# A change to a kernel

A Trainium2 kernel in raw Bass. Each change is traced through the code before it is run; then its result is given, and at the end why.

## The inputs

From the reference program:

~~~python
D_MODEL = 1024
BATCH = 1
SEQ = 512
DEPTH = 1
CHUNK = 64
Q_BLOCK = 128
POOL_WIDTH = D_MODEL // 2
POOL_WINDOWS = (2, 4, 8, 16)
N_POOL_GROUPS = len(POOL_WINDOWS)
POOL_GROUP = POOL_WIDTH // N_POOL_GROUPS
SB_HEAD_DIM = 64
SB_HEADS = (D_MODEL // 2) // SB_HEAD_DIM
SB_WIDTH = SB_HEADS * SB_HEAD_DIM
IN_WIDTH = POOL_WIDTH + 3 * SB_WIDTH
N_BRANCHES = 2
D_FF = 4 * D_MODEL
RMS_EPS = 1e-6
DEPTH_2 = 2
MIX_WIDTH = D_MODEL
MLA_HEADS = 8
MLA_NOPE_DIM = 64
MLA_ROPE_DIM = 32
MLA_V_DIM = 64
MLA_Q_LORA = 384
MLA_KV_LORA = 256
MLA_WIDTH = MLA_HEADS * MLA_V_DIM
ROPE_THETA = 10000.0
CONV_CH = MIX_WIDTH - MLA_WIDTH
CONV_GROUPS = 8
CONV_K = 31
IN_COLS = MLA_Q_LORA + MLA_KV_LORA + MLA_ROPE_DIM + 2 * CONV_CH
D_FF_2 = 2816
FFN_CONV_K = 3
EPS = 1e-6
_drawn_inputs = setup_inputs
def setup_inputs(seed=0):
    out = dict(first_inputs(seed))
    for name, value in second_inputs(seed + 1).items():
        if name != "x":
            out[name + "_2"] = value
    return out
def setup_inputs(seed=0):
    import zlib
    import numpy as np
    out = dict(_drawn_inputs(seed))
    spreads = {}
    factors = {'g_pre_mix': 2.958,
     'pool_scale': 4.649,
     'b_gate': 8.0,
     'g_post_mix': 3.762,
     'g_pre_mlp': 4.089,
     'g_post_mlp': 4.772,
     'g_mix_2': 8.0,
     'g_q_2': 8.0,
     'g_kv_2': 8.0,
     'b_dw_conv_2': 7.993,
     'g_conv_ln_2': 32.679,
     'b_conv_ln_2': 29.356,
     'g_ffn_2': 7.875,
     'b_dw_ffn_2': 8.0,
     'g_final_2': 7.784}
    for name, (base, spread) in spreads.items():
        noise = np.random.default_rng([zlib.crc32(name.encode()), seed]).standard_normal(out[name].shape)
        drawn = base * np.exp(spread * noise) if base else spread * noise
        out[name] = __import__('jax').numpy.asarray(drawn.astype(out[name].dtype))
    for name, factor in factors.items():
        out[name] = (out[name] * factor).astype(out[name].dtype)
    return out
~~~

## The kernel

This version passes the check below. Parts that the changes do not touch are left out, as marked.

~~~python
from contextlib import ExitStack
import concourse.bass as bass
from concourse import mybir
P = 128
D = 1024
S = 512
KT = D // P
HALF_TILES = KT // 2
TT = S // P
EPS = 1e-6
SLOTS = 4
CW = 512
HALF = D // 2
HT = HALF // P
# ... lines 15 to 32 left out
QT, KVT = QL // P, KVL // P
# ... lines 34 to 55 left out
C_PRE, C_PSC, C_BG, C_POST, C_PMLP, C_QMLP = 0, 8, 12, 28, 36, 44
N_ROWS1 = 52
L_MIX, L_GQ, L_GKV, L_BDW, L_GLN, L_BLN, L_FFN, L_BFF = 0, 8, 11, 13, 17, 21, 25, 33
N_ROWS2 = 77
L_TAP, L_FTAP = 128, 256
# ... lines 61 to 67 left out
N_OUT = N_PB1 + HT
N_UP = N_OUT + 2 * KT
N_DOWN = N_UP + F1G * KT
N_END1 = N_DOWN + 2 * F1T
# ... lines 72 to 138 left out
def two_blocks(nc, x, g_pre_mix, w_in, w_pool_mix, pool_scale, w_br_pool, w_br_sb, w_gate, b_gate,
# ... lines 140 to 142 left out
    with ExitStack() as ctx:
        def sb(name, shape, dt=F32):
            return ctx.enter_context(nc.sbuf_tensor(name, shape, dt))
        def sem(name):
            return ctx.enter_context(nc.semaphore(name))
# ... lines 148 to 166 left out
        x_t = sb("x_t", [P, KT, S])
        h_hi = sb("h_hi", [P, KT, S], F32R)
        h_lo = sb("h_lo", [P, KT, S], F32R)
        w_raw = sb("w_raw", [P, SLOTS, CW])
        w_hi = sb("w_hi", [P, SLOTS, CW], F32R)
        w_lo = sb("w_lo", [P, SLOTS, CW], F32R)
# ... lines 173 to 178 left out
        ones = sb("ones", [P, P])
        tri = sb("tri", [P, 2, P], F32R)
        cols1 = sb("cols1", [P, N_ROWS1])
        cols_all = sb("cols_all", [P, DEPTH2, N_COLS2])
        later = sb("later", [P, 2 * P])[:, :]
        consts = sb("consts", [P, 4 + LEFT])
        trig = sb("trig", [P, S])
        with nc.sbuf_tensor("sq_r", [P, 4, S], F32R) as sq_r:
            pass
        sq = sb("sq", [P, 4, S])
        tri_f = sq[:, 3, 0:2 * P].rearrange("p (a n) -> p a n", a=2)
        ssum = sb("ssum", [P, S])
        var = sb("var", [P, S])
        rs0 = sb("rs0", [P, S])
        rs1 = sb("rs1", [P, S])
# ... lines 194 to 199 stand in the diff
        ang, turns, pos_f = trig[:, :], arena[:, 10, :], arena[:, 11, :]
        rows1 = arena[0:N_ROWS1, 14, 0:P]
        rows2 = ssum[0:N_ROWS2, 0:DEPTH2 * P].rearrange("p (l n) -> p l n", l=DEPTH2)
        rows_tap = [rs0[:, 0:P], rs1[:, 0:P]]
        rows_turn = [rs0[:, P:2 * P], rs1[:, P:2 * P]]
        rows_ftap = [r[0:2 * F2T, 0:3 * P].rearrange("p (k n) -> p k n", k=3) for r in (var, rstd[:, 0, :])]
        arena_flat = arena[:, :, :].rearrange("p a n -> p (a n)")
# ... lines 207 to 219 left out
        mixg = arena[:, 0:8, :]
        xinc = arena[:, 8:12, :]
# ... lines 222 to 231 left out
        as_hi, as_lo = split[:, 0:4, :], split[:, 4:8, :]
# ... lines 233 to 263 left out
        bank_a = ctx.enter_context(nc.psum_tensor("bank_a", [P, 4, S], F32))
        bank_b = ctx.enter_context(nc.psum_tensor("bank_b", [P, 4, S], F32))
        sets = (bank_a, bank_b)
# ... lines 267 to 294 left out
        w_used = sem("w_used")
# ... lines 296 to 306 left out
        cols_made = sem("cols_made")
        cols_out = sem("cols_out")
        sq_ready = sem("sq_ready")
        sq_added = sem("sq_added")
        stat_ready = sem("stat_ready")
        var_ready = sem("var_ready")
        ln_ready = sem("ln_ready")
# ... lines 314 to 319 stand in the diff
        stage_ready = sem("stage_ready")
        u_out = sem("u_out")
        v_out = sem("v_out")
        vt_made = sem("vt_made")
        z_ready = sem("z_ready")
        soft_step = sem("soft_step")
# ... lines 326 to 352 left out
        xinc_ready = sem("xinc_ready")
        x_new = sem("x_new")
        x_new1 = sem("x_new1")
        xg_round = sem("xg_round")
        xg_ready = sem("xg_ready")
# ... lines 358 to 412 left out
        def _(sp_):
# ... lines 414 to 474 left out
            for l in range(DEPTH2):
# ... lines 476 to 488 left out
                for k in range(KT):
                    n = M_KV + k
                    slot = slot_of(n)
# ... lines 492 to 513 left out
                for i in range(PAIRS):
# ... lines 515 to 517 left out
                    slot = slot_of(n)[:, 0:2 * P].rearrange("p (k h c) -> p k h c", k=KVT, h=2)
# ... lines 519 to 522 left out
                    for k in range(QT):
                        n = M_PAIR + i * SLOTS + 1 + k
                        slot = slot_of(n)[:, 0:2 * P]
# ... lines 526 to 552 left out
        def _(pool):
# ... lines 554 to 589 left out
            def pool_group(g):
# ... lines 591 to 596 left out
                src, d, turn = u_pad[:, g, :], 1, 0
                while d < w:
# ... lines 599 to 602 left out
                    src, d, turn = dst, 2 * d, turn + 1
# ... lines 604 to 615 left out
            for l in range(DEPTH2):
# ... lines 617 to 634 left out
                pool.wait_ge(stat_ready, was["stat_ready"] + 4)
                add_squares(KT, sq0 + KT + KVT + QT + HT, added0 + KT + KVT + QT + HT - 4, was["stat_ready"] + 4)
        @block.scalar
        def _(act):
            def split1(n, i=0, per=0):
                s = n % SLOTS
                act.wait_ge(w_land[s], i * (16 * per // SLOTS) + landed1(n))
                if n >= SLOTS:
                    act.wait_ge(w_used, i * per + (n - SLOTS + 1))
                nc.scalar.activation(w_hi[:, s, :], w_raw[:, s, :], ACT.Copy).then_inc(w_round, 1)
            def rsqrt_guess(number):
                act.wait_ge(var_ready, number)
# ... lines 647 to 655 stand in the diff
                nc.scalar.activation(tok[:, 3, c], tok[:, 2, c], ACT.Ln).then_inc(tok_guess, 1)
                act.wait_ge(tok_guess, 2 * number + 1)
                nc.scalar.activation(tok[:, 4, c], tok[:, 3, c], ACT.Exp, scale=-0.5).then_inc(tok_guess, 1)
            at_row = 0
            for vec in (g_pre_mix, pool_scale, b_gate, g_post_mix, g_pre_mlp, g_post_mlp):
                rows = vec.shape[0] // P
                act.dma_start(rows1[at_row:at_row + rows, :],
# ... lines 663 to 668 left out
            def input_guess(pair):
                c = slice(2 * pair, 2 * pair + 2)
                act.wait_ge(in_step, 4 * pair + 1)
                nc.scalar.activation(tok[:, 3, c], tok[:, 2, c], ACT.Ln).then_inc(in_guess, 1)
                act.wait_ge(in_guess, 2 * pair + 1)
                nc.scalar.activation(tok[:, 4, c], tok[:, 3, c], ACT.Exp, scale=-0.5).then_inc(in_guess, 1)
# ... lines 675 to 681 left out
            for f in range(5, KT):
                nc.scalar.activation(x_t[:, f, :], bank_a[:, f - 4, :], ACT.Copy).then_inc(xt_out, 1)
            def input_hi(f, banks):
                nc.scalar.activation(h_hi[:, f, :], banks[:, f % 4, :], ACT.Copy,
                                     scale=cols1[:, C_PRE + f:C_PRE + f + 1]).then_inc(h_round, 1)
# ... lines 687 to 697 left out
            def put_out(kind, i, b):
# ... lines 699 to 703 left out
                else:
                    for j in range(2):
                        t = 2 * i + j
                        nc.scalar.activation(gates[:, t, :], bank_b[:, b + j, :], ACT.Identity,
                                             bias=cols1[:, C_BG + t:C_BG + t + 1]).then_inc(gate_out, 1)
# ... lines 709 to 784 left out
            act.wait_ge(w_used, N_MIX + 1)
            for g in range(HT):
                nc.scalar.activation(h_hi[:, HT + g, :], bank_b[:, g, :], ACT.Copy,
                                     scale=cols1[:, C_PSC + g:C_PSC + g + 1]).then_inc(y_round, 1)
# ... lines 789 to 796 left out
            def merge_hi(half):
                for j in range(4):
                    act.wait_ge(merge_ready, 4 * half + j + 1)
                    nc.scalar.activation(h_hi[:, 4 * half + j, :], merged[:, j % 2, :], ACT.Copy).then_inc(merge_round, 1)
            for k in range(HT):
                split1(N_SB1 + k)
            merge_hi(0)
            for k in range(HT):
                split1(N_PB1 + k)
            for k in range(HT):
                split1(N_OUT + k)
            act.wait_ge(w_used, N_PB1 + HT)
            merge_hi(1)
# ... lines 810 to 824 stand in the diff
                                     scale=cols1[:, C_PMLP + f:C_PMLP + f + 1]).then_inc(xg_round, 1)
                square(x_t[:, f, :], f, KT, KT - 1)
                if f >= 4:
                    split1(N_UP + f)
            def up1_out(g, i=0, gper=0):
                set_ = sets[g % 2]
                act.wait_ge(w_used, i * (gper * KT) + (N_UP + g * KT + KT))
# ... lines 832 to 836 left out
                split1(N_UP + SLOTS + (1 + g) * KT, i, gper * KT)
# ... lines 838 to 852 left out
            def act_split(acts, k, first=0, i=0):
                act.wait_ge(a_ready, i * 4 + (first + k + 1))
                nc.scalar.activation(as_hi[:, k % 4, :], acts[:, i * 4 + k, :], ACT.Copy).then_inc(as_round, 1)
            for k in range(4):
                act_split(act1, k)
            for k in range(4, KT):
                split1(N_UP + SLOTS + (F1G - 1) * KT + k)
            up1_out(F1G - 1)
            def act_pair(split_, acts, n, k, first=0, i=0):
                for two in range(2):
                    split_(n + 2 * two, i, 8)
                    split_(n + 2 * two + 1, i, 8)
                    act_split(acts, k + two, first, i)
            with act.Fori(0, F1T // 4 - 1) as i:
                for two in range(2):
                    act_pair(split1, act1, N_DOWN + 8 + 4 * two, 4 + 2 * two, 0, i)
            def split_layer(l, n, i=0, per=0):
                s, c = (first_chunk(l) + n) % SLOTS, width2(n)
# ... lines 871 to 881 stand in the diff
                sq0, added0, norm0 = was["sq_ready"], was["sq_added"], was["var_ready"]
                def split2(n, i=0, per=0):
                    split_layer(l, n, i, per)
                for f in range(KT):
                    if l == 0:
                        act.wait_ge(x_new1, KT + f + 1)
                    else:
                        act.wait_ge(x_new, was["x_new"] - KT + f + 1)
                    nc.scalar.activation(h_hi[:, f, :], x_t[:, f, :], ACT.Copy,
                                         scale=cols_all[:, l, L_MIX + f:L_MIX + f + 1]).then_inc(xg_round, 1)
                    square(x_t[:, f, :], f, sq0, added0)
# ... lines 893 to 936 left out
                def base(j):
                    act.wait_ge(diag_used, was[diag_used.name] + (j + 1) * GROUPS)
                    nc.scalar.activation(conv[:, j, :], conv_banks[j], ACT.Identity,
                                         bias=cols_all[:, l, L_BDW + j:L_BDW + j + 1]).then_inc(conv_ready, 1)
                act.wait_ge(w_used, was[w_used.name] + M_Q + KT)
                for t in range(QT):
                    nc.scalar.activation(lat_hi[:, t, :], bank_b[:, t, :], ACT.Copy,
                                         scale=cols_all[:, l, L_GQ + t:L_GQ + t + 1]).then_inc(lat_round, 1)
# ... lines 945 to 977 left out
                for g in range(BLOCKS + TURN_LAG + 1):
                    i, m = g // (2 * TT), g % (2 * TT)
                    n = g - EXP_LAG
                    if 0 <= n < BLOCKS:
# ... lines 982 to 985 left out
                        nc.scalar.activation(prob[:, b, :], s_banks[n % 2], ACT.Exp,
                                             bias=soft[:, 1, b:b + 1], accum_out=soft[:, 2, b:b + 1]).then_inc(p_exp, 1)
# ... lines 988 to 1022 left out
                for j in range(HT):
                    act.wait_ge(ln_out, was[ln_out.name] + j + 1)
                    nc.scalar.activation(un[:, j, :], conv[:, j, :], ACT.Silu, scale=cols_all[:, l, L_GLN + j:L_GLN + j + 1],
                                         bias=cols_all[:, l, L_BLN + j:L_BLN + j + 1]).then_inc(silu_ready, 1)
# ... lines 1027 to 1032 left out
                def input_hi(turn):
                    f = UP_ORDER[turn]
                    act.wait_ge(x_new, was["x_new"] + turn + 1)
                    nc.scalar.activation(h_hi[:, f, :], x_t[:, f, :], ACT.Copy,
                                         scale=cols_all[:, l, L_FFN + f:L_FFN + f + 1]).then_inc(xg_round, 1)
# ... lines 1038 to 1051 left out
                def mid_and_silu(g, i=0, gper=0):
                    if g:
                        act.wait_ge(a_ready, was[a_ready.name] + i * (2 * gper) + 2 * g)
                    for j in range(4):
                        tile = i * (2 * gper) + (2 * g + j % 2 + F2T * (j // 2))
                        act.wait_ge(z_out, was[z_out.name] + i * (4 * gper) + (4 * g + j + 1))
                        nc.scalar.activation(cz[:, j, :], zp[:, j, 1:1 + S], ACT.Identity,
                                             scale=cols_all[:, l, bass.ds(tile + (L_FTAP + 2 * F2T), 1)],
                                             bias=cols_all[:, l, bass.ds(tile + L_BFF, 1)]).then_inc(z_mid, 1)
# ... lines 1061 to 1093 left out
            for pair in range(2):
                for t in range(2 * pair, 2 * pair + 2):
                    act.wait_ge(yt_made, t + 1)
                    for half in range(2):
                        nc.scalar.activation(y_sq[:, 2 * t + half, :], y_bank(t, half), ACT.Square,
                                             accum_out=tok[:, half, t:t + 1]).then_inc(tok_sq, 1)
                tokens_guess(pair, slice(2 * pair, 2 * pair + 2))
        @block.vector
        def _(dve):
            def tt(out_, a, b, op):
                return nc.vector.tensor_tensor(out_, a, b, op)
            def stt(out_, a, s, b, op0, op1):
                return nc.vector.scalar_tensor_tensor(out=out_, in0=a, scalar=s, in1=b, op0=op0, op1=op1)
            def rest(out_, full, hi):
                return tt(out_, full, hi.bitcast(F32), ALU.subtract)
            def split_lo(n, c=CW, i=0, per=0):
# ... lines 1110 to 1118 stand in the diff
                stt(rs0[:, :], rs0[:, :], -0.5, var[:, :], ALU.mult, ALU.mult).then_inc(newton, 1)
                dve.wait_ge(newton, 2 * number)
                stt(rstd[:, slot, :], rs0[:, :], 1.5, rs1[:, :], ALU.add, ALU.mult).then_inc(rstd_ready, 1)
            def rstd_into(number, bank, width, beside=None):
                dve.wait_ge(stat_ready, number)
                nc.vector.tensor_scalar(var[:, :], bank, 1.0 / width, EPS, ALU.mult, ALU.add).then_inc(var_ready, 1)
                if beside is not None:
                    beside()
                dve.wait_ge(guess_ready, number)
                tt(rs0[:, :], rs1[:, :], rs1[:, :], ALU.mult).then_inc(newton, 1)
                dve.wait_ge(newton, 2 * number - 1)
                stt(rs0[:, :], rs0[:, :], -0.5, var[:, :], ALU.mult, ALU.mult).then_inc(newton, 1)
                dve.wait_ge(newton, 2 * number)
                stt(rstd[:, 0, :], rs0[:, :], 1.5, rs1[:, :], ALU.add, ALU.mult).then_inc(rstd_ready, 1)
                dve.wait_ge(rstd_ready, number)
            def add_square(t, before_sq, before_add, before_stat):
                if t == 0:
                    return
                dve.wait_ge(sq_ready, before_sq + t + 1)
                if t == 1 and before_stat:
                    dve.wait_ge(stat_ready, before_stat)
                if t > 1:
                    dve.wait_ge(sq_added, before_add + t - 1)
                tt(ssum[:, :], sq[:, 0, :] if t == 1 else ssum[:, :], sq[:, t % 4, :], ALU.add).then_inc(sq_added, 1)
            def tokens_var(number, c):
                tt(tok[:, 2, c], tok[:, 0, c], tok[:, 1, c], ALU.add).then_inc(tok_step, 1)
                dve.wait_ge(tok_step, 5 * number + 1)
                nc.vector.tensor_scalar(tok[:, 2, c], tok[:, 2, c], 1.0 / D, EPS, ALU.mult, ALU.add).then_inc(tok_step, 1)
            def tokens_rstd(number, c):
                dve.wait_ge(tok_guess, 2 * number + 2)
                tt(tok[:, 5, c], tok[:, 4, c], tok[:, 4, c], ALU.mult).then_inc(tok_step, 1)
                dve.wait_ge(tok_step, 5 * number + 3)
                stt(tok[:, 5, c], tok[:, 5, c], -0.5, tok[:, 2, c], ALU.mult, ALU.mult).then_inc(tok_step, 1)
                dve.wait_ge(tok_step, 5 * number + 4)
                stt(tok[:, 6, c], tok[:, 5, c], 1.5, tok[:, 4, c], ALU.add, ALU.mult).then_inc(tok_step, 1)
                dve.wait_ge(tok_step, 5 * number + 5)
            def input_var(pair):
                c = slice(2 * pair, 2 * pair + 2)
                dve.wait_ge(tok_sq, 2 * pair + 2)
                nc.vector.tensor_scalar(tok[:, 2, c], tok[:, 0, c], 1.0 / D, EPS, ALU.mult, ALU.add).then_inc(in_step, 1)
            def input_rstd(pair):
                c = slice(2 * pair, 2 * pair + 2)
                dve.wait_ge(in_guess, 2 * pair + 2)
                tt(tok[:, 5, c], tok[:, 4, c], tok[:, 4, c], ALU.mult).then_inc(in_step, 1)
                dve.wait_ge(in_step, 4 * pair + 2)
                stt(tok[:, 5, c], tok[:, 5, c], -0.5, tok[:, 2, c], ALU.mult, ALU.mult).then_inc(in_step, 1)
                dve.wait_ge(in_step, 4 * pair + 3)
                stt(tok[:, 6, c], tok[:, 5, c], 1.5, tok[:, 4, c], ALU.add, ALU.mult).then_inc(in_step, 1)
                dve.wait_ge(in_step, 4 * pair + 4)
# ... lines 1168 to 1173 stand in the diff
            nc.vector.tensor_copy(cols1[:, :], bank_b[:, 0, 0:N_ROWS1]).then_inc(cols_out, 1)
            input_var(0)
            input_rstd(0)
            first_normed(0)
            first_normed(1)
            input_var(1)
            input_rstd(1)
# ... lines 1181 to 1183 left out
            nc.vector.tensor_copy(x_t[:, 4, :], bank_a[:, 0, :]).then_inc(xt_out_b, 1)
            split_lo(0)
            def first_lo(f, banks):
                dve.wait_ge(h_round, f + 1)
                stt(h_lo[:, f, :], banks[:, f % 4, :], cols1[:, C_PRE + f:C_PRE + f + 1],
                    h_hi[:, f, :].bitcast(F32), ALU.mult, ALU.subtract).then_inc(h_ready, 1)
# ... lines 1190 to 1299 left out
            for n in range(DEPTH2):
                dve.wait_ge(cols_made, n + 2)
                bank, cols = bank_b[:, n, :], cols_all[:, n, :]
                nc.vector.tensor_copy(cols[:, 0:N_ROWS2], bank[:, 0:N_ROWS2]).then_inc(cols_out, 1)
                nc.vector.tensor_copy(cols[:, L_TAP:L_FTAP], bank[:, L_TAP:L_FTAP]).then_inc(cols_out, 1)
                nc.vector.tensor_copy(cols[:, L_FTAP:N_COLS2], bank[:, L_FTAP:N_COLS2]).then_inc(cols_out, 1)
            for k in range(1, HT):
                split_lo(N_PB0 + k)
            def attention_gated(half):
                dve.wait_ge(w_used, (N_SB0, N_SB1)[half] + HT)
                dve.wait_ge(gate_ready, (1, 3)[half])
                for j in range(4):
                    tt(t_sb[:, j, :], bank_a[:, j, :], gates[:, 8 + 4 * half + j, :], ALU.mult).then_inc(sb_out, 1)
            def merge(half):
                dve.wait_ge(w_used, (N_PB0, N_PB1)[half] + HT)
                dve.wait_ge(gate_ready, (2, 4)[half])
                for j in range(5):
                    if j < 4:
                        tt(t_pb[:, j % 2, :], bank_b[:, j, :], gates[:, 4 * half + j, :], ALU.mult).then_inc(pb_out, 1)
                    if j >= 1:
                        dve.wait_ge(merge_round, 4 * half + j)
                        rest(h_lo[:, 4 * half + j - 1, :], merged[:, (j - 1) % 2, :],
                             h_hi[:, 4 * half + j - 1, :]).then_inc(merge_split, 1)
                    if j < 4:
                        dve.wait_ge(pb_out, 4 * half + j + 1)
                        dve.wait_ge(sb_out, 4 * half + j + 1)
                        tt(merged[:, j % 2, :], t_pb[:, j % 2, :], t_sb[:, j, :], ALU.add).then_inc(merge_ready, 1)
            attention_gated(0)
            for k in range(HT):
                split_lo(N_SB1 + k)
            merge(0)
            for k in range(HT):
                split_lo(N_PB1 + k)
            dve.wait_ge(trig_sin, 1)
            nc.vector.tensor_scalar(trig[ND:P, :], trig[ND:P, :], consts[ND:P, 3:4], MLA_SCALE, ALU.mult, ALU.mult).then_inc(trig_step, 1)
            nc.vector.memset(trig[0:ND, :], MLA_SCALE).then_inc(trig_step, 1)
            attention_gated(1)
            for k in range(HT):
                split_lo(N_OUT + k)
# ... lines 1339 to 1374 stand in the diff
                for j in range(4):
                    t = 4 * g + j
                    if j == 1:
                        split_lo(N_UP + SLOTS + (1 + g) * KT, CW, i, gper * KT)
                    dve.wait_ge(relu_sq, i * (4 * gper) + (t + 1))
                    tt(act1[:, i * (4 * gper) + t, :], relu[:, j, :], r2, ALU.mult).then_inc(a_ready, 1)
                for k in range(1, 4):
                    split_lo(N_UP + SLOTS + (1 + g) * KT + k, CW, i, gper * KT)
            for k in range(4, KT):
                split_lo(N_UP + SLOTS + k)
            rstd_of(2, bank_b[:, 3, :], 0)
            dve.wait_ge(rstd_ready, 2)
            tt(r2, rstd[:, 0, :], rstd[:, 0, :], ALU.mult).then_inc(r2_ready, 1)
# ... lines 1388 to 1394 left out
            def act_lo(acts, k, first=0, i=0):
                dve.wait_ge(as_round, i * 4 + (first + k + 1))
                rest(as_lo[:, k % 4, :], acts[:, i * 4 + k, :], as_hi[:, k % 4, :]).then_inc(as_ready, 1)
            def lo_pair(acts, n, k, first=0, i=0):
                for two in range(2):
                    split_lo(n + 2 * two, CW, i, 8)
                    split_lo(n + 2 * two + 1, CW, i, 8)
                    act_lo(acts, k + two, first, i)
            for k in range(4):
                act_lo(act1, k)
            for k in range(4, KT):
                split_lo(N_UP + SLOTS + (F1G - 1) * KT + k)
            up1_act(F1G - 1)
# ... lines 1408 to 1418 stand in the diff
                if e >= 3:
                    split_lo(N_END1 + e)
            x_update(1, 1, cols_all[:, 0, L_MIX:L_MIX + KT], input_split)
            for l in range(DEPTH2):
                was = before(l)
                m0, sq0, added0, norm0 = first_chunk(l), was["sq_ready"], was["sq_added"], was["var_ready"]
                def input_lo(f, number, col):
                    dve.wait_ge(xg_round, was["xg_round"] + number)
                    stt(h_lo[:, f, :], x_t[:, f, :], cols_all[:, l, col + f:col + f + 1], h_hi[:, f, :].bitcast(F32),
                        ALU.mult, ALU.subtract).then_inc(xg_ready, 1)
                def x_add(f, set_):
                    tt(x_t[:, f, :], x_t[:, f, :], set_[:, f % 4, :], ALU.add).then_inc(x_new, 1)
                if l > 0:
                    dve.wait_ge(w_used, m0 - 2)
                    for f in range(KT + 1):
                        if f == 4:
                            dve.wait_ge(w_used, m0)
# ... lines 1436 to 1450 left out
                def projected(dst, bank):
                    tt(dst, bank, norm, ALU.mult).then_inc(proj_out, 1)
# ... lines 1453 to 1660 left out
            for f in range(KT):
                if f == 4:
                    dve.wait_ge(w_used, first_chunk(DEPTH2))
                tt(x_t[:, f, :], x_t[:, f, :], sets[f // 4][:, f % 4, :], ALU.add).then_inc(x_new, 1)
# ... lines 1665 to 1676 left out
        def _(pe):
            def use(n, i=0, per=0):
                pe.wait_ge(w_split, i * per + (n + 1))
                return n % SLOTS
            def mm3(out_, a_hi, a_lo, b_hi, b_lo, start, stop, loose=False):
                nc.tensor.matmul(out_, a_hi, b_hi, start=start, stop=False, skip_group_check=loose)
                nc.tensor.matmul(out_, a_hi, b_lo, start=False, stop=False, skip_group_check=loose)
                return nc.tensor.matmul(out_, a_lo, b_hi, start=False, stop=stop, skip_group_check=loose)
            def wide(set_, s, b_hi, b_lo, start, stop, tiles=4, late=None):
                order = list(range(tiles))
                if late is not None:
                    order.remove(late[0])
                    order.append(late[0])
                for j in order:
                    if late is not None and j == late[0]:
                        pe.wait_ge(late[1], late[2])
                    c = slice(j * P, j * P + P)
                    last = mm3(set_[:, j, :], w_hi[:, s, c], w_lo[:, s, c], b_hi, b_lo, start, stop)
                last.then_inc(w_used, 1)
# ... lines 1696 to 1707 stand in the diff
                for f in range(4):
                    last = nc.tensor.transpose(bank_a[:, f, t * P:t * P + P], x_in[t][:, 1, f * P:f * P + P], ident[:, :])
                last.then_inc(xt_made, 1)
            def normed(half, t):
                pe.wait_ge((xn_first, xn_second)[half], t + 1)
                for f in range(4):
                    last = nc.tensor.transpose(sets[1 - half][:, f, t * P:t * P + P], x_norm[:, t, half, f * P:f * P + P], ident[:, :])
                last.then_inc(ht_made, 1)
# ... lines 1716 to 1727 left out
            def fill(n):
# ... lines 1729 to 1740 left out
                for r in range(2):
# ... lines 1742 to 1744 left out
                    for j in range(2):
                        c = slice(r * 2 * P + j * P, r * 2 * P + j * P + P)
                        last = mm3(banks[:, j, :], w_hi[:, s, c], w_lo[:, s, c], h_hi[:, k, :], h_lo[:, k, :], k == 0, k == KT - 1)
# ... lines 1748 to 1758 left out
            def log_sums(g):
# ... lines 1760 to 1763 left out
                for kb2 in range(kb, TT):
                    off, n = L_OFF[kb2], S - Q0[kb2]
                    z0 = Q0[kb2] - Q0[kb]
                    for part in (l_hi, l_lo):
                        last = nc.tensor.matmul(bank_a[:, g % 2, z0:z0 + n], tri[:, 0 if kb2 == kb else 1, :],
# ... lines 1769 to 1782 left out
            def turn_values(i, b):
                pe.wait_ge(v_out, i + 1)
                for j in range(TT):
                    c = slice(j * P, j * P + P)
                    last = nc.tensor.transpose(bank_b[:, b + 1, c], v_f[:, c], ident[:, :])
# ... lines 1788 to 1807 left out
            for g in range(HT):
# ... lines 1809 to 1811 left out
                last = mm3(bank_b[:, g, :], w_hi[:, s, c], w_lo[:, s, c], pool_hi[:, g, :], pool_lo[:, g, :], True, True)
# ... lines 1813 to 1815 left out
            for t in range(TT):
                for f in range(4):
                    last = nc.tensor.transpose(bank_a[:, f, t * P:t * P + P], x_in[t][:, 0, f * P:f * P + P], ident[:, :])
            last.then_inc(xt_late, 1)
            for k in range(HT):
                if k == 2:
# ... lines 1822 to 1824 left out
                    for n in range(DEPTH2):
                        bank = bank_b[:, n, :]
                        nc.tensor.transpose(bank[:, 0:N_ROWS2], rows2[:, n, :], ident[0:N_ROWS2, 0:N_ROWS2])
                        nc.tensor.transpose(bank[:, L_TAP:L_FTAP], rows_turn[n], ident[:, :])
                        for tap in range(3):
                            c = L_FTAP + tap * 2 * F2T
                            last = nc.tensor.transpose(bank[:, c:c + 2 * F2T], rows_ftap[n][:, tap, :],
                                                       ident[0:2 * F2T, 0:2 * F2T])
                        last.then_inc(cols_made, 1)
# ... lines 1834 to 1839 left out
            for k in range(HT):
                s = use(N_PB0 + k)
                wide(bank_b, s, h_hi[:, HT + k, :], h_lo[:, HT + k, :], k == 0, k == HT - 1)
            pe.wait_ge(sb_out, 4)
            for k in range(HT):
                s = use(N_SB1 + k)
                wide(bank_a, s, o_hi[:, k, :], o_lo[:, k, :], k == 0, k == HT - 1)
            pe.wait_ge(pb_out, 4)
            for k in range(HT):
                s = use(N_PB1 + k)
# ... lines 1850 to 1862 stand in the diff
                    if g == 0:
# ... lines 1864 to 1869 stand in the diff
            with pe.Fori(0, F1G // 2 - 1) as i:
                up1(bank_b, 1, i, 2, (3, var_ready, 2))
                pe.wait_ge(relu_out, i * 8 + 4)
                up1(bank_a, 2, i, 2)
# ... lines 1874 to 1887 stand in the diff
                pe.wait_ge(as_ready, as_before + 1)
                wide(bank_a, s, as_hi[:, 0, :], as_lo[:, 0, :], True, False)
                s = use(n + 1)
                pe.wait_ge(as_ready, as_before + 2)
                wide(bank_a, s, as_hi[:, 1, :], as_lo[:, 1, :], False, False)
                pe.wait_ge(out_of_set, emptied + 4)
                for k in range(2):
                    s = use(n + 2 + k)
                    wide(bank_b, s, as_hi[:, k, :], as_lo[:, k, :], k == 0, False)
                looped = (pairs - 2) // 2
                with pe.Fori(0, looped) as i:
                    for p in range(1, 3):
                        down_pair(n, p, False, False, as_before, i)
# ... lines 1901 to 1907 stand in the diff
                def project(set_, n0, tiles, late=None):
                    for k in range(KT):
                        s = use(m0 + n0 + k)
                        pe.wait_ge(xg_ready, was[xg_ready.name] + k + 1)
                        wide(set_, s, h_hi[:, k, :], h_lo[:, k, :], k == 0, k == KT - 1, tiles, late if k == 0 else None)
                if l > 0:
# ... lines 1914 to 1919 left out
                def conv_taps(j, groups):
                    for r in groups:
# ... lines 1922 to 1924 left out
                        for c in range(4):
                            rows = slice(c * LANES, c * LANES + LANES)
                            last = nc.tensor.matmul(conv_banks[j][rows, :], diag[:, r, rows],
                                                    stacks[j % 2][:, c, SHIFTS * r:SHIFTS * r + S],
                                                    start=r == 0, stop=r == GROUPS - 1)
                        last.then_inc(diag_used, 1)
                pe.wait_ge(proj_out, was[proj_out.name] + 4)
                for k in range(KT):
                    s = use(m0 + M_KV + k)
                    for j in range(KVT + 1):
                        c = slice(j * P, j * P + P) if j < KVT else slice(KV_COLS - P, KV_COLS)
                        last = mm3(bank_a[:, j, :], w_hi[:, s, c], w_lo[:, s, c], h_hi[:, k, :], h_lo[:, k, :],
                                   k == 0, k == KT - 1)
                    last.then_inc(w_used, 1)
# ... lines 1939 to 1947 left out
                for kk in range(KVT):
                    s = use(m0 + M_V + kk)
                    for t in range(TT):
                        c = slice(t * P, t * P + P)
                        last = mm3(bank_a[:, t, :], lat_hi[:, QT + kk, c], lat_lo[:, QT + kk, c], w_hi[:, s, :], w_lo[:, s, :],
# ... lines 1953 to 1956 left out
                def queries(i, k):
                    s = use(m0 + M_PAIR + i * SLOTS + 1 + k)
                    pe.wait_ge(lat_ready, was[lat_ready.name] + KVT + k + 1)
                    for hd in range(2):
                        c = slice(hd * P, hd * P + P)
                        last = mm3(q_bank(i, hd), w_hi[:, s, c], w_lo[:, s, c], lat_hi[:, k, :], lat_lo[:, k, :],
                                   k == 0, k == QT - 1)
                    last.then_inc(w_used, 1)
                def keys(i):
                    s = use(m0 + M_PAIR + i * SLOTS)
                    for kk in range(KVT):
                        c = slice(kk * P, kk * P + P)
                        last = mm3(k_bank(i), w_hi[:, s, c], w_lo[:, s, c], lat_hi[:, QT + kk, :], lat_lo[:, QT + kk, :],
# ... lines 1970 to 1988 left out
                def transposed(g):
# ... lines 1990 to 1994 left out
                    for kb in range(TT):
                        c = slice(kb * P, kb * P + P)
                        last = nc.tensor.transpose(bank_a[:, g % 2, c], prob[:, g % TT, c], ident[:, :])
                    last.then_inc(pt_made, 1)
                def values2(j):
# ... lines 2000 to 2008 left out
                    for kb in range(TT):
                        for hd in range(2):
                            rows = slice(hd * ND, hd * ND + ND)
                            last = nc.tensor.matmul(bank_b[rows, i % 2, c], vv[:, kb, i, rows],
# ... lines 2013 to 2015 left out
                def beside(i, m):
                    if m == 2 * TT - 1 and i + 2 < PAIRS:
                        pe.wait_ge(q_made, was[q_made.name] + 2 * i + 4)
                        keys(i + 2)
                    elif 2 <= m < 2 + QT and i + 1 < PAIRS:
                        if m == 2:
                            pe.wait_ge(qk_ready, was[qk_ready.name] + (i + 1) * 4 + 2)
                            if i == 0:
                                pe.wait_ge(conv_ready, was[conv_ready.name] + 2)
                        queries(i + 1, m - 2)
                pe.wait_ge(vv_ready, was[vv_ready.name] + TT)
                conv_taps(0, range(GROUPS))
                def conv_mean():
                    pe.wait_ge(q_made, was[q_made.name] + 2 * PAIRS)
                    for j in range(HT):
                        pe.wait_ge(conv_ready, was[conv_ready.name] + j + 1)
                        last = nc.tensor.matmul(bank_b[:, 3, :], ones[:, :], conv[:, j, :], start=j == 0, stop=j == HT - 1)
# ... lines 2033 to 2124 left out
~~~

## The check

Each version is built for the chip and then run in the instruction-level simulator with its race detector on. The run must end, and the outputs must be finite and agree with the reference within bounds. A version can fail by a data race, a semaphore race, a deadlock, NaN or inf, wrong values, a read of memory that it has not written, or a refusal by the build. The simulator fills memory that was never written with NaN and refuses most reads of bytes that still belong to an earlier tile. The race detector takes semaphore waits and drains, with what follows from them, as order. Queue order serves between TensorE's matmuls and transposes, except in the row-tile case below; on another engine it does not order a compute instruction's write after an earlier compute instruction's read, whatever the distance. It also counts as data races, when nothing orders them, two engines on one PSUM bank and 32-partition quadrant, reads included; two matmuls from different row tiles of one tiling mode into one bank and quadrant; and two Pool instructions in which different Q7 cores both read or both write the same 16 partitions, the cores being counted from each operand's start partition. A wait on an engine's compute instruction covers its earlier compute instructions. Most reads of SBUF or PSUM bytes last written under another tensor's name are refused, padding included.

## Change 1, to the kernel above

~~~diff
--- before.py
+++ after.py
@@ -194,6 +194,7 @@
         rstd = sb("rstd", [P, 2, S])
         tok = sb("tok", [P, 8, TT])
         soft = sb("soft", [P, 4, 4])
+        eps_col = sb("eps_col", [P, 1])
         x_in = [x_first[:, t::KT + HALF_TILES, :] for t in range(TT)]
         x_norm = arena[:, 20:28, :].rearrange("p (t a) n -> p t a n", t=TT)
         pos_i = arena[:, 8, :].bitcast(I32)
@@ -314,6 +315,8 @@
         guess_ready = sem("guess_ready")
         newton = sem("newton")
         rstd_ready = sem("rstd_ready")
+        post_made = sem("post_made")
+        eps_set = sem("eps_set")
         h_round = sem("h_round")
         h_ready = sem("h_ready")
         stage_round = sem("stage_round")
@@ -647,9 +650,9 @@
                 nc.scalar.activation(rs0[:, :], var[:, :], ACT.Ln).then_inc(ln_ready, 1)
                 act.wait_ge(ln_ready, number)
                 nc.scalar.activation(rs1[:, :], rs0[:, :], ACT.Exp, scale=-0.5).then_inc(guess_ready, 1)
-            def square(src, t, before_sq, before_add, on_pe=False):
+            def square(src, t, before_sq, before_add):
                 if t >= 4:
-                    act.wait_ge(sq_added, before_add + (t - 3 if on_pe else max(t - 4, 1)))
+                    act.wait_ge(sq_added, before_add + max(t - 4, 1))
                 nc.scalar.activation(sq[:, t % 4, :], src, ACT.Square).then_inc(sq_ready, 1)
             def tokens_guess(number, c):
                 act.wait_ge(tok_step, 5 * number + 2)
@@ -810,15 +813,27 @@
             for k in range(N_OUT + SLOTS, N_OUT + KT + SLOTS):
                 split1(k)
             nc.scalar.preload_act_table_set(LN_EXP)
-            def post_squares(last_chunk, tiles, before_sq, before_add):
-                act.wait_ge(w_used, last_chunk + 1)
+            def post_squares(tiles, number, last_chunk, before_sq, before_add):
                 for f in tiles:
-                    square(sets[f // 4][:, f % 4, :], f, before_sq, before_add, True)
-            post_squares(N_OUT + KT - 1, range(4), 0, 0)
-            for k in range(N_OUT + KT + SLOTS, N_UP + SLOTS):
+                    if f >= 4 and f < KT - 1:
+                        act.wait_ge(post_made, 3 * number + f - 3)
+                    else:
+                        act.wait_ge(w_used, last_chunk + 1)
+                    square(sets[f // 4][:, f % 4, :], f, before_sq, before_add)
+            def post_guess(number):
+                act.wait_ge(stat_ready, number)
+                if number == 1:
+                    act.wait_ge(eps_set, 1)
+                nc.scalar.activation(rs0[:, :], bank_a[:, 0, :], ACT.Ln, scale=1.0 / D, bias=eps_col[:, :]).then_inc(ln_ready, 1)
+                act.wait_ge(ln_ready, number)
+                nc.scalar.activation(rs1[:, :], rs0[:, :], ACT.Exp, scale=-0.5).then_inc(guess_ready, 1)
+            post_squares(range(4), 0, N_OUT + KT - 1, 0, 0)
+            for k in range(N_OUT + KT + SLOTS, N_UP + 2):
                 split1(k)
-            post_squares(N_UP - 1, range(4, 8), 0, 0)
-            rsqrt_guess(1)
+            post_squares(range(4, KT), 0, N_UP - 1, 0, 0)
+            split1(N_UP + 2)
+            post_guess(1)
+            split1(N_UP + 3)
             for f in range(KT):
                 act.wait_ge(x_new1, f + 1)
                 nc.scalar.activation(h_hi[:, f, :], x_t[:, f, :], ACT.Copy,
@@ -871,11 +886,12 @@
                 act.wait_ge(w_land[s], i * (16 * pieces2(n) * per // SLOTS) + landed2(l, n))
                 act.wait_ge(w_used, i * per + (first_chunk(l) + n - SLOTS + 1))
                 nc.scalar.activation(w_hi[:, s, 0:c], w_raw[:, s, 0:c], ACT.Copy).then_inc(w_round, 1)
-            post_squares(N_END1 - 3, range(4), 2 * KT, 2 * (KT - 1))
-            for n in range(3):
+            post_squares(range(4), 1, N_END1 - 3, 2 * KT, 2 * (KT - 1))
+            for n in range(2):
                 split_layer(0, n)
-            post_squares(N_END1 - 1, range(4, 8), 2 * KT, 2 * (KT - 1))
-            rsqrt_guess(3)
+            post_squares(range(4, KT), 1, N_END1 - 1, 2 * KT, 2 * (KT - 1))
+            split_layer(0, 2)
+            post_guess(3)
             act.wait_ge(cols_out, 1 + 3 * DEPTH2)
             for l in range(DEPTH2):
                 was = before(l)
@@ -1110,9 +1126,11 @@
                 s = n % SLOTS
                 dve.wait_ge(w_round, i * per + (n + 1))
                 rest(w_lo[:, s, 0:c], w_raw[:, s, 0:c], w_hi[:, s, 0:c]).then_inc(w_split, 1)
-            def rstd_of(number, bank, slot, width=D):
+            def rstd_of(number, bank, slot, width=D, beside=None):
                 dve.wait_ge(stat_ready, number)
                 nc.vector.tensor_scalar(var[:, :], bank, 1.0 / width, EPS, ALU.mult, ALU.add).then_inc(var_ready, 1)
+                if beside is not None:
+                    beside()
                 dve.wait_ge(guess_ready, number)
                 tt(rs0[:, :], rs1[:, :], rs1[:, :], ALU.mult).then_inc(newton, 1)
                 dve.wait_ge(newton, 2 * number - 1)
@@ -1168,6 +1186,7 @@
             def first_normed(t):
                 nc.vector.tensor_scalar(x_norm[:, t, 0, :], x_in[t][:, 0, :], tok[:, 6, t:t + 1], None,
                                         ALU.mult).then_inc(xn_first, 1)
+            nc.vector.memset(eps_col[:, :], EPS).then_inc(eps_set, 1)
             for rows in rows_tap:
                 nc.vector.memset(rows[P - LANES:P, P - LANES:P], 0.0).then_inc(tap_zero, 1)
             dve.wait_ge(cols_made, 1)
@@ -1339,36 +1358,38 @@
             merge(1)
             for n in range(N_OUT + SLOTS, N_OUT + KT + SLOTS):
                 split_lo(n)
-            def post_out(tiles, col, before_sq):
+            def post_out(tiles, col, before_sq, before_add, before_stat):
                 for f in tiles:
                     dve.wait_ge(sq_ready, before_sq + f + 1)
+                    if f < KT - 1:
+                        add_square(f, before_sq, before_add, before_stat)
                     nc.vector.tensor_scalar(mixg[:, f, :], sets[f // 4][:, f % 4, :], cols1[:, col + f:col + f + 1],
                                             None, ALU.mult).then_inc(mix_out, 1)
             def x_update(slot, turn, gains, beside=None):
                 dve.wait_ge(mix_out, KT * (turn + 1))
-                for f in range(KT + 2):
-                    if f < KT:
-                        tt(xinc[:, f % 4, :], mixg[:, f, :], rstd[:, slot, :], ALU.mult).then_inc(xinc_ready, 1)
-                    e = f - 1
-                    if 0 <= e < KT:
-                        dve.wait_ge(xinc_ready, turn * KT + e + 1)
-                        tt(x_t[:, e, :], x_t[:, e, :], xinc[:, e % 4, :], ALU.add).then_inc(x_new1, 1)
-                    e = f - 2
-                    if e >= 0:
-                        dve.wait_ge(xg_round, turn * KT + e + 1)
-                        stt(h_lo[:, e, :], x_t[:, e, :], gains[:, e:e + 1],
-                            h_hi[:, e, :].bitcast(F32), ALU.mult, ALU.subtract).then_inc(xg_ready, 1)
-                        if beside is not None:
-                            beside(e)
-            post_out(range(4), C_POST, 0)
-            for n in range(N_OUT + KT + SLOTS, N_UP + SLOTS):
+                for f in range(KT):
+                    if f == 0:
+                        tt(xinc[:, 0, :], mixg[:, 0, :], rstd[:, slot, :], ALU.mult).then_inc(xinc_ready, 1)
+                    dve.wait_ge(xinc_ready, turn * KT + f + 1)
+                    tt(x_t[:, f, :], x_t[:, f, :], xinc[:, f % 4, :], ALU.add).then_inc(x_new1, 1)
+                    if f + 1 < KT:
+                        tt(xinc[:, (f + 1) % 4, :], mixg[:, f + 1, :], rstd[:, slot, :], ALU.mult).then_inc(xinc_ready, 1)
+                    dve.wait_ge(xg_round, turn * KT + f + 1)
+                    stt(h_lo[:, f, :], x_t[:, f, :], gains[:, f:f + 1],
+                        h_hi[:, f, :].bitcast(F32), ALU.mult, ALU.subtract).then_inc(xg_ready, 1)
+                    if beside is not None:
+                        beside(f)
+            post_out(range(4), C_POST, 0, 0, 0)
+            for n in range(N_OUT + KT + SLOTS, N_UP + 2):
                 split_lo(n)
-            post_out(range(4, KT), C_POST, 0)
-            rstd_of(1, bank_a[:, 0, :], 1)
+            post_out(range(4, KT), C_POST, 0, 0, 0)
+            rstd_of(1, bank_a[:, 0, :], 1, D, lambda: split_lo(N_UP + 2))
             dve.wait_ge(rstd_ready, 1)
             def up_split(e):
                 if e >= 4:
                     split_lo(N_UP + e)
+                elif e == 1:
+                    split_lo(N_UP + 3)
             x_update(1, 0, cols1[:, C_PMLP:C_PMLP + KT], up_split)
             r2 = rstd[:, 1, :]
             def up1_act(g, i=0, gper=0):
@@ -1408,11 +1429,11 @@
             with dve.Fori(0, F1T // 4 - 1) as i:
                 for two in range(2):
                     lo_pair(act1, N_DOWN + 8 + 4 * two, 4 + 2 * two, 0, i)
-            post_out(range(4), C_QMLP, 2 * KT)
-            for n in range(3):
+            post_out(range(4), C_QMLP, 2 * KT, 2 * (KT - 1), 2)
+            for n in range(2):
                 split_lo(N_END1 + n)
-            post_out(range(4, KT), C_QMLP, 2 * KT)
-            rstd_of(3, bank_a[:, 0, :], 1)
+            post_out(range(4, KT), C_QMLP, 2 * KT, 2 * (KT - 1), 2)
+            rstd_of(3, bank_a[:, 0, :], 1, D, lambda: split_lo(N_END1 + 2))
             dve.wait_ge(rstd_ready, 3)
             dve.wait_ge(cols_out, 1 + 3 * DEPTH2)
             def input_split(e):
@@ -1696,12 +1717,22 @@
             def total(bank, added):
                 pe.wait_ge(sq_added, added)
                 nc.tensor.matmul(bank, ones[:, :], ssum[:, :], start=True, stop=True).then_inc(stat_ready, 1)
-            def total_squares(tiles, before_sq, before_mix):
+            def total_squares(before_sq, before_add, before_mix):
                 pe.wait_ge(mix_out, before_mix + 1)
-                for f in tiles:
-                    pe.wait_ge(sq_ready, before_sq + f + 1)
-                    nc.tensor.matmul(bank_a[:, 0, :], ones[:, :], sq[:, f % 4, :], start=f == 0,
-                                     stop=f == KT - 1).then_inc(sq_added if f < KT - 1 else stat_ready, 1)
+                pe.wait_ge(sq_added, before_add + KT - 2)
+                nc.tensor.matmul(bank_a[:, 0, :], ones[:, :], ssum[:, :], start=True, stop=False).then_inc(sq_added, 1)
+                pe.wait_ge(sq_ready, before_sq + KT)
+                nc.tensor.matmul(bank_a[:, 0, :], ones[:, :], sq[:, 3, :], start=False, stop=True).then_inc(stat_ready, 1)
+            def last_two(n, b_hi, b_lo):
+                two = [use(n), use(n + 1)]
+                for j in range(4):
+                    c = slice(j * P, j * P + P)
+                    for k in range(2):
+                        last = mm3(bank_b[:, j, :], w_hi[:, two[k], c], w_lo[:, two[k], c], b_hi[k], b_lo[k], False, k == 1)
+                        if j == 3:
+                            last.then_inc(w_used, 1)
+                    if j < 3:
+                        last.then_inc(post_made, 1)
             pe.wait_ge(consts_made, 2)
             def raw_second(t):
                 pe.wait_ge(x_land[t], 16)
@@ -1850,13 +1881,13 @@
                 wide(bank_b, s, h_hi[:, HT + k, :], h_lo[:, HT + k, :], k == 0, k == HT - 1)
             for half, branch_out in enumerate((sb_out, pb_out)):
                 pe.wait_ge(branch_out, 8)
-                for k in range(KT):
+                for k in range(KT - 2 * half):
                     s = use(N_OUT + half * KT + k)
                     pe.wait_ge(merge_split, k + 1)
                     wide(sets[half], s, h_hi[:, k, :], h_lo[:, k, :], k == 0, k == KT - 1)
-                    if half == 1 and k == HT - 1:
-                        total_squares(range(4), 0, 0)
-            total_squares(range(4, KT), 0, 0)
+            last_two(N_UP - 2, [h_hi[:, k, :] for k in (KT - 2, KT - 1)],
+                     [h_lo[:, k, :] for k in (KT - 2, KT - 1)])
+            total_squares(0, 0, 0)
             def up1(set_, g, i=0, gper=0, late=None):
                 for k in range(KT):
                     s = use(N_UP + g * KT + k, i, gper * KT)
@@ -1864,6 +1895,7 @@
                         pe.wait_ge(xg_ready, k + 1)
                     wide(set_, s, h_hi[:, k, :], h_lo[:, k, :], k == 0, k == KT - 1, late=late if k == 0 else None)
             pe.wait_ge(var_ready, 1)
+            pe.wait_ge(ln_ready, 1)
             pe.wait_ge(mix_out, KT)
             up1(bank_a, 0)
             total(bank_b[:, 3, :], 2 * (KT - 1))
@@ -1874,14 +1906,14 @@
                 pe.wait_ge(relu_out, i * 8 + 8)
             up1(bank_b, F1G - 1)
             def down_pair(n, p, first, last, as_before, i=0):
-                for c in range(4):
+                for c in range(2 if last and n == N_DOWN else 4):
                     k, half = pair_of(c)
                     s = use(n + 4 * p + c, i, 8)
                     pe.wait_ge(as_ready, i * 4 + (as_before + 2 * p + k + 1))
                     wide(sets[half], s, as_hi[:, (2 * p + k) % 4, :], as_lo[:, (2 * p + k) % 4, :],
                          first and k == 0, last and k == 1)
-                    if last and c == 2 and n == N_DOWN:
-                        total_squares(range(4), 2 * KT, KT)
+                if last and n == N_DOWN:
+                    last_two(N_END1 - 2, [as_hi[:, (2 * p + k) % 4, :] for k in range(2)], [as_lo[:, (2 * p + k) % 4, :] for k in range(2)])
             def down_all(n, pairs, as_before, out_of_set, emptied):
                 pe.wait_ge(out_of_set, emptied)
                 s = use(n)
@@ -1901,7 +1933,7 @@
                 for p in range(1 + 2 * looped, pairs):
                     down_pair(n, p, False, p == pairs - 1, as_before)
             down_all(N_DOWN, F1T // 2, 0, relu_out, 4 * (F1G - 1))
-            total_squares(range(4, KT), 2 * KT, KT)
+            total_squares(2 * KT, 2 * (KT - 1), KT)
             for l in range(DEPTH2):
                 was = before(l)
                 m0, added0, norm0 = first_chunk(l), was["sq_added"], was["var_ready"]
~~~

### Trace

1. The diff, hunk by hunk.
- New SBUF tensor `eps_col` [128,1]; new semaphores `post_made`, `eps_set`.
- ACT `square` loses `on_pe`; its wait is `sq_added >= before_add + max(t-4,1)`.
- ACT `post_squares` waits on `post_made` for f=4..6; new `post_guess` reads `bank_a[:, 0, :]` with Ln into `rs0`; `rsqrt_guess(1)` and `(3)` are removed; the `split1` and `split_layer` calls move.
- DVE `rstd_of` gains `beside`; memset of `eps_col`.
- DVE `post_out` calls `add_square` (`ssum`, `sq`, `sq_added`); `x_update` is reordered; `split_lo` calls move.
- PE `total_squares` becomes two matmuls into `bank_a[:, 0, :]`; new `last_two` into `bank_b`, incrementing `post_made` and `w_used`.
- PE loop `range(KT - 2*half)`; new wait `ln_ready >= 1`; `down_pair` shortened; second `total_squares`.

2. `eps_col`. DVE writes it under its own name with `.then_inc(eps_set, 1)`. ACT waits `eps_set >= 1` in `post_guess(1)` before the first read. It is a [128,1] fp32 SBUF bias, which ACT accepts. The growth is a few bytes, so no space sum is formed.

3. Weight slots in `last_two(N_UP-2)`. N_UP = N_OUT+16. PE needs `w_split >= N_UP-1`, then `>= N_UP`. DVE runs `split_lo` for N_OUT+12 to N_UP+1 between its two `post_out` calls. ACT `split1(N_UP+1)` waits `w_used >= N_UP-2`, which `wide` of chunk N_UP-3 gives before `last_two`. `split1(N_UP+2)` needs `w_used >= N_UP-1`, given at j=3, k=0, the last use of that slot. `split1(N_UP+3)` needs N_UP, given at j=3, k=1. No cycle forms here, and the `w_used` total is unchanged: 6 from `wide` plus 2.

4. `post_made`. First call: j=0,1,2 give 1,2,3. ACT with number 0 waits `f-3` = 1,2,3 for f=4,5,6, reading `bank_b[:, 0..2]` while PE writes later banks. For f=7 it waits `w_used >= N_UP`. Second call gives 4,5,6, and number 1 waits 3+f-3 = 4,5,6. The counts match.

5. `merge_split` waits dropped for k=6,7 of half 1. Half 0 ran k=0..7 and PE already waited `merge_split >= 8` there. In `down_pair`, c=2,3 lose their `as_ready` waits; by the hand-written first pair in `down_all`, c=0,1 are k=0,1 into `bank_a`, and those waits cover both tiles. `pair_of` itself is left out.

6. `sq` slots and `sq_added`. DVE `add_square` for f=1..6 gives `sq_added` 1..6. PE waits `>= KT-2 = 6`, and its `ssum` matmul makes 7, the same KT-1 that `square(x_t, f, KT, KT-1)` counts from. ACT `square` t=4 overwrites `sq[:,0]` after `sq_added >= 1` (add t=1 read slots 0 and 1). t=5 overwrites slot 1 after `>= 1`. t=6 overwrites slot 2 after `>= 2`; t=7 overwrites slot 3 after `>= 3`. Each slot's reader is covered. The sum is sq0..sq6 in `ssum` plus `sq[:,3]` holding tile 7, so the value is complete. In the second round `before_stat = 2` orders the `ssum` overwrite after the `total` matmul.

7. `ssum` at the first round aliases `rows2`. PE's transposes of `rows2` end in `cols_made`, and DVE waited `cols_made >= 3` earlier in its stream. That wait closes the overwrite.

8. PE's write to `bank_a[:, 0, :]`. It waits `mix_out >= 1`; the DVE read of that bank for f=0 produced that increment after `sq_ready >= 1`, which covers ACT's square of it. In `post_out` each DVE read of a bank follows `sq_ready >= f+1`, so ACT and DVE do not meet on it.

9. The readers of the total. PE's second matmul increments `stat_ready` to 1. Then:
- ACT `post_guess(1)`: `act.wait_ge(stat_ready, number)`, `act.wait_ge(eps_set, 1)`, then `activation(rs0[:, :], bank_a[:, 0, :], ACT.Ln, ...)`.
- DVE `rstd_of(1, bank_a[:, 0, :], ...)`: `dve.wait_ge(stat_ready, number)`, then `tensor_scalar(var[:, :], bank, 1.0 / width, EPS, ...)`.

Both read the whole of bank 0 of `bank_a`, all 128 partitions, so all four quadrants. Does anything order the two reads?

10. ACT's waits before the Ln. The removed `rsqrt_guess(1)` carried `act.wait_ge(var_ready, number)` and read `var` in SBUF; that wait left with it. What remains before the Ln: `split1(N_UP+2)` waits `w_land` and `w_used >= N_UP-1` (PE, before `total_squares`); `post_squares` waits `post_made`, `w_used`, `sq_added <= 3`; `eps_set` comes from an early memset. The `w_land` DMA of chunk N_UP+2 refills the slot of chunk N_UP-2, whose `split_lo` precedes `rstd_of` on DVE. `stat_ready` follows `sq_added >= 6`, a DVE instruction earlier than the `var` one. None of these follows the `var` instruction.

11. DVE's waits before the `var` instruction. `post_out` waits `sq_ready` up to 8, ACT instructions earlier than the Ln. `stat_ready` comes from PE. `beside()` with its `w_round` wait for `split1(N_UP+2)`, and `dve.wait_ge(guess_ready, 1)`, both come after the PSUM read. So neither read is ordered after the other; one increment releases both engines together.

12. The check counts two engines on one PSUM bank and quadrant as a data race, reads included. The Trainium skill, "PSUM — Partial Sum Buffer", states the same for the chip: a ScalarE read with a VectorE read on one bank and quadrant raises `PSUM_COLLISION`, and colliding readers mostly get wrong data. The pair from step 9 is such a conflict, and it repeats at `post_guess(3)` against `rstd_of(3, bank_a[:, 0, :], ...)`.

13. Remaining places. PE's `up1(bank_a, 0)` overwrites bank 0 after `var_ready >= 1` and the new `ln_ready >= 1`, which covers both readers in round one. In round two the PE waits before `project` are left out. `ln_ready` and `guess_ready` each get one increment per `post_guess`, as before.

14. `x_update`. At f=0, `xinc[:,0]` is written, waited (`xinc_ready >= 1`), and added. At f=3, `xinc[:,0]` is rewritten for tile 4; its reader was the add of f=0, covered through `xg_round >= 1`, since ACT waited `x_new1 >= 1`. At f=6 slot 3 is rewritten after `xg_round >= 6`. At f=7 no new product is issued. The `split_lo` order is N_UP+2, N_UP+3 at e=1, N_UP+4 at e=4, matching ACT's order; PE chunks N_UP and N_UP+1 are already split.

15. Weighing. The counts, slots and sums in steps 2 to 8, 13 and 14 close. The fault left is the unordered ACT and DVE read of `bank_a[:, 0, :]` after `stat_ready >= 1`. The missing order holds on every schedule, and it is reached in the first post-mix norm, before anything in round two. The forecast is a data race in the form of a PSUM bank conflict.

Verdict before the run: it fails with a data race (chance of passing: 4 in 100).

### Result

The version failed with a data race.

~~~text
PsumBankConflict: PSUM bank conflict (core 0): Activation READ(bank_a) and the earlier DVE READ(bank_a) both use PSUM bank 0, partitions 0-31, and nothing orders them: the earlier instruction is DVE instruction #381 and engine Activation is only synchronized with DVE instructions through #378.
Prior Instruction I-5802 : DVE TensorScalarPtr wait:S[stat_ready]>=1 out=[dt.float32@var_set:[[512, 128], [1, 512]]] in=[dt.float32@bank_a_set:[[2048, 128], [1, 512]], 0.0009765625, 0.000001] op0=AluOpType.mult reverse0=False op1=AluOpType.add reverse1=False apply_transpose=False is_tensor_scalar_addr=False is_scalar_tensor_tensor=False is_tensor_tensor_scan=False negate_second_output=False  update:S[var_ready]++1
Current Instruction I-2409 : ACT Activation wait:S[eps_set]>=1 out=[dt.float32@rs0_set:[[512, 128], [1, 512]]] in=[dt.float32@bank_a_set:[[2048, 128], [1, 512]], dt.float32@eps_col_set:[[1, 128], [1, 1]], 0.0009765625, 0] func=ActivationFunctionType.Ln  update:S[ln_ready]++1
  Fi
~~~

## Trying a fix

Step 9 found this: ACT's Ln (I-2409) and DVE's `var` instruction (I-5802, #381) read `bank_a` bank 0, while ACT knows DVE only through #378. DVE must wait for `ln_ready`; an ACT wait on `var_ready` would restore the removed chain. Shared `rstd_of` also mends number 3.

~~~diff
--- before.py
+++ after.py
@@ -1129,4 +1129,6 @@
             def rstd_of(number, bank, slot, width=D, beside=None):
                 dve.wait_ge(stat_ready, number)
+                if beside is not None:
+                    dve.wait_ge(ln_ready, number)
                 nc.vector.tensor_scalar(var[:, :], bank, 1.0 / width, EPS, ALU.mult, ALU.add).then_inc(var_ready, 1)
                 if beside is not None:
~~~

The `var` read now follows the completed Ln in numbers 1 and 3. `rstd_of(2, ...)` passes no `beside`, so its `rsqrt_guess` cycle is avoided. `post_guess` needs only `stat_ready`, `eps_set` and the weight splits before it, none of which follows `var`, and no count or space changes. The remaining risk is a hidden second fault, likely around the left-out waits of round two; `xg_ready` should cover the bank's next overwrite. Chance of passing: 87 in 100.

The patched version passed the check.

The run confirms the wait on both calls with `beside`; the patched version was not run on a chip. It cures the fault, since DVE's read now follows the completed Ln. PE's `ln_ready >= 1` wait becomes redundant, since `var_ready >= 1` now follows the Ln. ACT could instead wait on `var_ready` in `post_guess`. The forecast's `rsqrt_guess` for number 2 and its weight-split claim rested on left-out lines.

## Why change 1 failed

Two engines may not use one PSUM bank and 32-partition quadrant without an order between them, reads included. The check states this, and the Trainium skill, "PSUM — Partial Sum Buffer", agrees.

Before the change only DVE read the total from the bank; `rsqrt_guess` waited on `var_ready` and took its Ln from `var` in SBUF.

A chip would meet the fault when the reads overlap: that page reports `PSUM_COLLISION` and mostly wrong data for colliding readers (not run here).

The trace in hindsight. Steps 9 to 12 decided it: they asked what orders the two readers of the total, and found no wait that links them.

Step 5 rested on the left-out `pair_of`, step 13 on left-out PE waits before `project`, and step 10's remark on the `w_land` DMA on left-out load lines. The patched version changes only `rstd_of`, so those places raised nothing in the simulator once the wait was added. The failing run did not reach the repeat at `post_guess(3)` named in step 12; the patched version closes it with the same `ln_ready` wait.

To carry over. When a change moves an engine's input from an SBUF copy to the PSUM bank itself, list every engine that uses that bank and, for each two that touch the same 32-partition quadrant, check that waits order one access after the other's completion, directly or through another engine. A shared wait on the producing matmul does not separate two readers.
